# A change to a kernel

A Trainium2 kernel in raw Bass. Each change is traced through the code before it is run; then its result is given, and at the end why.

## The inputs

From the reference program:

~~~python
D_MODEL = 1024
BATCH = 1
SEQ = 256
DEPTH = 2
N_A_LAYERS = DEPTH // 2
N_B_LAYERS = DEPTH - N_A_LAYERS
CHUNK = 128
A_EXPAND = 2
A_WIDTH = A_EXPAND * D_MODEL
A_GROUPS = 16
A_GROUP_DIM = A_WIDTH // A_GROUPS
HEAD_DIM = 64
N_Q_HEADS = D_MODEL // HEAD_DIM
N_KV_HEADS = max(1, N_Q_HEADS // 8)
Q_PER_KV = N_Q_HEADS // N_KV_HEADS
B_WIDTH = N_Q_HEADS * HEAD_DIM
KV_WIDTH = N_KV_HEADS * HEAD_DIM
WINDOW = 128
ROPE_THETA = 10000.0
EPS = 1e-5
N_MIXERS = 2
N_RET_LAYERS = (DEPTH + 1) // 2
N_MLA_LAYERS = DEPTH // 2
DN_ALPHA = (2.0 * DEPTH) ** 0.25
DN_BETA = (8.0 * DEPTH) ** -0.25
LN_EPS = 1e-5
ROPE_BASE = 10000.0
RET_HEADS = 4
RET_DK = D_MODEL // RET_HEADS
RET_DV = 2 * RET_DK
RET_HK = RET_HEADS * RET_DK
RET_HV = RET_HEADS * RET_DV
RET_IN = 2 * RET_HK + 2 * RET_HV
RET_CHUNK = 128
MLA_HEADS = 8
MLA_NOPE = 128
MLA_ROPE = 64
MLA_VDIM = 128
MLA_Q_RANK = 384
MLA_KV_RANK = 256
MLA_IN = MLA_Q_RANK + MLA_KV_RANK + MLA_ROPE
MLA_QBLOCK = 128
PEER_HEADS = 8
def setup_inputs(seed=0):
    out = dict(first_inputs(seed))
    for name, value in second_inputs(seed + 1).items():
        if name != "x":
            out[name + "_2"] = value
    return out
def setup_inputs(seed=0):
    import zlib
    import numpy as np
    out = dict(_drawn_inputs(seed))
    spreads = {}
    factors = {'a_norm_g': 5.345,
     'a_ln_g': 8.0,
     'a_ln_b': 8.0,
     'a_bs': 8.0,
     'kv_norm_g': 8.0,
     'b_kv': 4.573,
     'b_norm_g': 8.0,
     'b_bq': 8.0,
     'b_sinks': 3.894,
     'ret_gn_g_2': 8.0,
     'ret_gn_b_2': 8.0,
     'mla_q_norm_2': 8.0,
     'mla_kv_norm_2': 8.0,
     'peer_u_2': 2.94}
    for name, (base, spread) in spreads.items():
        noise = np.random.default_rng([zlib.crc32(name.encode()), seed]).standard_normal(out[name].shape)
        drawn = base * np.exp(spread * noise) if base else spread * noise
        out[name] = __import__('jax').numpy.asarray(drawn.astype(out[name].dtype))
    for name, factor in factors.items():
        out[name] = (out[name] * factor).astype(out[name].dtype)
    return out
~~~

## The kernel

This version passes the check below. Parts that the changes do not touch are left out, as marked.

~~~python
from contextlib import ExitStack
import numpy as np
import concourse.bass as bass
from concourse import mybir
P = 128
T = 256
NB = T // P
D = 1024
DC = D // P
W_A = 2048
RING = 2
SPLIT = 4
GATED = 28
# ... lines 14 to 19 left out
PK_H, NKEYS, TOPK = 8, 128, 16
# ... lines 21 to 45 left out
def attention_stages(name):
    return [(f"{name}_{kind}{k}", 1) for kind, k in attention_order(name)]
X_STAGES = [
# ... lines 49 to 56 left out
def first_index(stages):
    at, out = 0, {}
    for name, n in stages:
        out[name] = at
        at += n
    return out, at
SLAB0, N_SLABS = first_index(SLAB_STAGES)
X0, _ = first_index(X_STAGES)
# ... lines 65 to 72 left out
def tiles_before(slab):
    return sum(1 for name, count in SLAB_STAGES for n in range(count)
               if gives_tile(name, n) and SLAB0[name] + n < slab and (SLAB0[name] + n) % 4 == slab % 4)
# ... lines 76 to 82 left out
def build(nc, h_kept, slabs, x_in, cols_in, rows_in, ws_in, keys_in, pos_row, pos_col, rope_in, diff_in, out):
    f32, u32, i32 = mybir.dt.float32, mybir.dt.uint32, mybir.dt.int32
    f32r = mybir.dt.float32r
    ALU, ACT, AX = mybir.AluOpType, mybir.ActivationFunctionType, mybir.AxisListType
    ctx = ExitStack()
    with ctx:
        def sb(name, shape, dt=f32):
            return ctx.enter_context(nc.sbuf_tensor(name, shape, dt))
        made = {}
        def sem(name):
            if name not in made:
                made[name] = ctx.enter_context(nc.semaphore(name))
            return made[name]
        def twin(name, shape, dt, other):
            return nc.alloc_sbuf_tensor_at(name, shape, dt, offset=other)
        def here():
            return (nc.sbuf_base + 31) // 32 * 32
        big_at = here()
        big = sb("big", [P, NKEYS * T])
# ... lines 102 to 109 stand in the diff
        ident = sb("ident", [P, P])
        iota = sb("iota", [P, P])
        picksT = sb("picksT", [P, 3, T])
        cols = sb("cols", [P, N_COLS])
        rope_row = sb("rope_row", [P, NB, 2, 32])
        st = sb("st", [P, 8, 6])
        mv = sb("mv", [P, 8, 2])
        rstd = sb("rstd", [P, 8])
        mx = sb("mx", [P, 32])
        negm = sb("negm", [P, 32])
# ... lines 120 to 126 stand in the diff
                return a
            names = "abcd"[:len(shape)]
            return a.rearrange(f"p ({' '.join(names)}) -> p {' '.join(names)}",
                               **dict(zip(names[1:], shape[1:])))
        def area(off, *shape):
            return shaped(big[:, off:off + int(np.prod(shape))], shape)
        def area_r(name, off, *shape):
            return shaped(twin(name, [P, int(np.prod(shape))], f32r, big_at + 4 * off)[:, :], shape)
        def col(name, i):
            return cols[:, COL0[name] + i:COL0[name] + i + 1]
        def bc(ap, axis, n):
            shape = list(ap.shape)
            shape.insert(axis, n)
# ... lines 140 to 150 left out
        hKV_hi = area_r("hKV_hi", 26624, DC, T)
        hKV_lo = area_r("hKV_lo", 17152, DC, T)
# ... lines 153 to 164 left out
        B_qT = area(5888, DC, T)
# ... lines 166 to 170 left out
        B_gT = area(21248, DC, T)
        B_yT = area(23296, DC, T)
        B_yh = area_r("B_yh", 0, DC, T)
        B_yl = area_r("B_yl", 2048, DC, T)
# ... lines 175 to 205 left out
        M_oTh = area_r("M_oTh", 21248, DC, T)
        M_oTl = area_r("M_oTl", 25856, DC, T)
# ... lines 208 to 211 left out
        K_eq = area(28672, PK_H, TOPK, TOPK)
        keysT = area(28672, 16, NKEYS)
        K_top = area(30720, 16, TOPK)
        K_iu = area(30976, 16, TOPK).bitcast(u32)
        K_if = area(31232, 16, TOPK)
        K_ts = area(31488, PK_H, TOPK)
        K_pu = area(31616, PK_H, TOPK).bitcast(u32)
        K_au = area(31744, PK_H, TOPK).bitcast(u32)
        K_af = area(31872, PK_H, TOPK)
        K_sum = mx[:, 0:PK_H]
        K_ungated = big[:, GATED * 512:]
        assert GATED * 512 <= 22528 and GROUPS == 2 * 32 and GATED + 32 <= 64
# ... lines 224 to 229 stand in the diff
        slab_loaded = [[sem(f"slab_loaded{i}_{half}") for half in range(2)] for i in range(RING)]
        hi_ready = sem("hi_ready")
        split_ready = sem("split_ready")
        half_done = sem("half_done")
        g_free = [sem(f"g_free{i}") for i in range(4)]
        x_full = sem("x_full")
        x_free = [sem(f"x_free{i}") for i in range(4)]
        dve_step, act_step, pool_step = sem("dve_step"), sem("act_step"), sem("pool_step")
        block = ctx.enter_context(nc.Block())
        def fours(eng, n):
            if n % 4 or n < 8:
                for j in range(n):
                    yield j, j
            else:
                with eng.Fori(0, n // 4) as it:
                    for j in range(4):
                        yield j, it * 4 + j
        def at(n, size):
            return bass.ds(n * size, size) if not isinstance(n, int) else slice(n * size, (n + 1) * size)
# ... lines 249 to 251 left out
        def x_tile(eng, stage, i):
            x = X0[stage] + i
            eng.wait_ge(x_full, x + 1)
            return X[x % 4], x_free[x % 4]
        def x_read(eng, stage, i=None):
            tiles = range(max(0, XTILES[stage] - 4), XTILES[stage]) if i is None else [i]
            for k in tiles:
                x = X0[stage] + k
                eng.wait_ge(x_free[x % 4], x // 4 + 1)
        def g_tile(eng, stage, j, n):
            s = SLAB0[stage] + j
            eng.wait_ge(half_done, n * 2 + 2 * (SLAB0[stage] + 1))
            return G[s % 4], g_free[s % 4]
        def w_tile(eng, stage, g, b):
# ... lines 266 to 268 left out
            else:
                eng.wait_ge(half_done, 2 * (SLAB0[stage] + WIDE[stage] * (g + 1)))
            return G[s % 4], g_free[s % 4]
        def g_read(eng, stage):
            for n in range(max(0, SLABS[stage] - 4), SLABS[stage]):
                if gives_tile(stage, n):
                    s = SLAB0[stage] + n
                    eng.wait_ge(g_free[s % 4], tiles_before(s) + 1)
# ... lines 277 to 281 left out
        def _(sp):
# ... lines 283 to 289 left out
            with sp.Fori(1, N_SLABS // RING) as it:
                for j in range(RING):
                    for half in range(2):
                        sp.wait_ge(split_ready, it * (2 * RING) + (2 * (j - RING) + half + 1))
                        load(j, half, slabs[bass.ds(it * RING + j, 1)].rearrange("a p n -> (a p) n"))
# ... lines 295 to 304 left out
        def _(pe):
            def rounds(n):
# ... lines 307 to 309 left out
                else:
                    with pe.Fori(0, n // 4) as it:
                        for j in range(4):
                            yield j, it
            def half_ready(s, r, half):
                pe.wait_ge(split_ready, r * 8 + (2 * s + half + 1))
                return 2 * (s % 2) + half
            def bank_free(s, r):
                before = tiles_before(s)
                if before or not isinstance(r, int) or r:
                    pe.wait_ge(g_free[s % 4], r + before)
            def triple(out, stationary, moving, start, stop):
                (a_hi, a_lo), (b_hi, b_lo) = stationary, moving
                nc.tensor.matmul(out, a_hi, b_hi, start=start, stop=False, skip_group_check=True)
                nc.tensor.matmul(out, a_hi, b_lo, start=False, stop=False, skip_group_check=True)
                return nc.tensor.matmul(out, a_lo, b_hi, start=False, stop=stop, skip_group_check=True)
            def wide_half(stage, g, p, half, src, blocks):
                q = 2 * ((SLAB0[stage] + g * WIDE[stage] + p) % 2) + half
                for i in range(2):
                    c = 4 * p + 2 * half + i
                    for b in blocks:
                        last = triple(G[wide_slab(stage, g, b) % 4][:, :],
                                      [x[:, c, b * P:(b + 1) * P] for x in src],
                                      [x[:, q, i * 512:(i + 1) * 512] for x in (w_hi, w_lo)],
                                      c == 0, c == 4 * WIDE[stage] - 1)
                return last
            def project_wide(stage, src, ready=None, first=0):
                per, groups = WIDE[stage], SLABS[stage] // WIDE[stage]
                def inputs_ready(g, p, half):
                    half_ready(SLAB0[stage] + g * per + p, 0, half)
                    if ready is not None:
                        pe.wait_ge(ready, 2 * p + half + 1)
                for g in range(first, groups):
# ... lines 343 to 345 left out
                    for p in range(per - 2 if tail else per):
                        for half in range(2):
                            inputs_ready(g, p, half)
                            wide_half(stage, g, p, half, src, range(NB)).then_inc(half_done, 1)
                    if tail:
# ... lines 351 to 355 left out
                        for p in (per - 2, per - 1):
                            for half in range(2):
                                wide_half(stage, g, p, half, src, [1]).then_inc(half_done, 1)
            def lead_wide(stage, src, transpose_second, second_ready):
                bank_free(wide_slab(stage, 0, 0), 0)
                for p in range(2):
                    for half in range(2):
                        half_ready(SLAB0[stage] + p, 0, half)
# ... lines 364 to 368 left out
                for p in range(2):
                    for half in range(2):
                        wide_half(stage, 0, p, half, src, [1]).then_inc(half_done, 1)
            def project_slab(s, r, src, k, rows):
                hi, lo = src
                bank_free(s, r)
                bank = G[s % 4]
                for half in range(2):
                    q = half_ready(s, r, half)
                    kh = (k + 1) // 2
                    for i in range(kh if half == 0 else k - kh):
                        c = half * kh + i
                        for a in range(2):
                            act = [x[:, c, a * P:(a + 1) * P] if rows else x[:, c, :] for x in src]
                            w = [x[:, q, i * 256:(i + 1) * 256] if rows else x[:, q, i * 256 + a * P:i * 256 + (a + 1) * P]
                                 for x in (w_hi, w_lo)]
                            last = triple(bank[:, a * T:(a + 1) * T], act if rows else w, w if rows else act,
                                          c == 0 and a == 0, c == k - 1)
                    last.then_inc(half_done, 1)
            def row_block(s, src, b, half):
                q = 2 * (s % 2) + half
                for i in range(4):
                    c = 4 * half + i
                    last = triple(G[s % 4][:, b * T:(b + 1) * T], [x[:, c, b * P:(b + 1) * P] for x in src],
                                  [x[:, q, i * 256:(i + 1) * 256] for x in (w_hi, w_lo)],
                                  c == 0 and b == 0, c == DC - 1)
                return last
            def lead_rows(stage, src, transpose_second, second_ready):
                for s in (SLAB0[stage], SLAB0[stage] + 1):
                    bank_free(s, 0)
                    for half in range(2):
                        half_ready(s, 0, half)
                        row_block(s, src, 0, half)
                    if s == SLAB0[stage]:
                        transpose_second()
                second_ready()
# ... lines 405 to 410 stand in the diff
                    project_slab(s0 + j, r, src, k, rows)
            def project_rows(stage, src, k):
                project(stage, src, k, True)
            def project_cols(stage, src, k):
                project(stage, src, k, False)
            def x_begin(stage, i):
                x = X0[stage] + i
                if x >= 4:
                    pe.wait_ge(x_free[x % 4], x // 4)
                return X[x % 4]
            def transpose_rows(stage, src, chunks=DC, tiles=None):
                for i in range(XTILES[stage]) if tiles is None else tiles:
                    tile = x_begin(stage, i)
# ... lines 424 to 440 left out
            def attention(name, scores, transposes, values):
                for kind, k in attention_order(name):
                    stage = f"{name}_{kind}{k}"
# ... lines 444 to 458 left out
            hT = (hT_hi, hT_lo)
# ... lines 460 to 463 left out
            lead_wide("a_v", hT, lambda: transpose_block("a_tr", xs, "xs_a", 1), lambda: block_taken("a_tr", 1))
            project_wide("a_v", hT, first=1)
            project_cols("a_u", hT, DC)
# ... lines 467 to 476 left out
            project_cols("a_g", hT, DC)
# ... lines 478 to 480 left out
            lead_wide("b_q", hT, lambda: transpose_block("b_tr", xs, "xs_b", 1), lambda: pe.wait_ge(sem("b_rest"), 4))
            project_wide("b_q", hT, first=1)
            x_read(pe, "b_tr")
            project_rows("b_kv", (hKV_hi, hKV_lo), DC)
            project_cols("b_g", hT, DC)
# ... lines 486 to 526 left out
            lead_wide("r_v", hT, lambda: transpose_block("r_tr", h, "h_b", 1), lambda: block_taken("r_tr", 1))
            project_wide("r_v", hT, first=1)
            project_cols("r_qk", hT, DC)
            project_slab(SLAB0["r_g"], 0, hT, DC, False)
# ... lines 531 to 548 left out
            for n in (1, 2):
                project_slab(SLAB0["r_g"] + n, 0, hT, DC, False)
            for n in range(3, 8):
                project_slab(SLAB0["r_g"] + n, 0, hT, DC, False)
# ... lines 553 to 556 left out
            def experts(l):
# ... lines 558 to 560 left out
                project_cols(f"pq{l}", hT, DC)
# ... lines 562 to 564 left out
                    tile = x_begin(f"p_s{l}", i)
                    for a in range(4):
                        hc = 4 * (i % 4) + a
                        last = nc.tensor.matmul(tile[:, a * P:(a + 1) * P], K_q[:, hc, (i // 4) * P:(i // 4 + 1) * P],
                                                keysT[:, hc, :], start=True, stop=True)
                    last.then_inc(x_full, 1)
                project(f"u{l}", hT, DC, False, count=GATED)
                for b in range(NB):
                    pe.wait_ge(sem(f"picks{l}"), b + 1)
                    tile = x_begin(f"p_kt{l}", b)
                    for a in range(3):
                        last = nc.tensor.transpose(tile[:, a * P:(a + 1) * P], picks[:, b, a, :], ident[:, :])
                    last.then_inc(x_full, 1)
# ... lines 578 to 584 stand in the diff
                            pe.wait_ge(sem(f"hot1_{l}"), it * 8 + (2 * j + g + 1))
                            pe.wait_ge(sem(f"hot2_{l}"), it * 8 + (2 * j + g + 1))
                            for q in range(4):
                                last = nc.tensor.matmul(X[gate_bank(l, g)][:, q * P:(q + 1) * P], hot[:, 1, g, q, :],
# ... lines 589 to 595 stand in the diff
                def v_tile(j, a, i, start, stop):
                    b, d = i // 2, i % 2
                    act = [x[:, (2 * j + a) % 4, b * P:(b + 1) * P] for x in hT]
                    w = [x[:, 2 * ((s0 + j) % 2) + a, d * 512:(d + 1) * 512] for x in (w_hi, w_lo)]
                    return triple(X[(y0 + i) % 4][:, :], act, w, start, stop)
                def v_slab(j, r, first):
                    for a in range(2):
                        half_ready(s0 + j, r, a)
                        pe.wait_ge(sem(f"gated_split{l}"), r * 8 + (2 * j + a + 1))
                        for i in range(4):
                            last = v_tile(j, a, i, first and a == 0, False)
                        last.then_inc(half_done, 1)
                for j in range(4):
                    v_slab(j, 0, j == 0)
                with pe.Fori(1, 15) as it:
                    for j in range(4):
                        v_slab(j, it, False)
                for j in range(2):
                    v_slab(j, 15, False)
                for b in range(NB):
                    for j, a in ((2, 0), (2, 1), (3, 0), (3, 1)):
                        final = (j, a) == (3, 1)
                        if b == 0:
                            half_ready(s0 + j, 15, a)
# ... lines 620 to 624 left out
                        if b == 1 and not final:
                            last.then_inc(half_done, 1)
                pe.wait_ge(x_full, y0 + 4)
                pe.sem_inc(half_done, 1)
# ... lines 629 to 631 left out
            lead_rows("m_in", hT, lambda: transpose_block("m_tr", h, "h_ffn0", 1), lambda: block_taken("m_tr", 1))
            project_slab(SLAB0["m_in"] + 2, 0, hT, DC, True)
# ... lines 634 to 642 left out
            def half_used(stage, i):
                pe.wait_ge(x_full, X0[stage] + i + 1)
                pe.sem_inc(half_done, 1)
            for j in range(SLABS["m_q"]):
                for half in range(2):
                    q = half_ready(SLAB0["m_q"] + j, 0, half)
                    stage, i = ("m_qr", half) if j == 0 else ("m_qn", 2 * (j - 1) + half)
                    tile = x_begin(stage, i)
                    for c in range(3):
                        for a in range(2):
                            o = tile[:, a * T:(a + 1) * T]
                            if j == 0:
                                last = triple(o, [x[:, c, a * P:(a + 1) * P] for x in cT],
                                              [x[:, q, c * T:(c + 1) * T] for x in (w_hi, w_lo)],
                                              c == 0 and a == 0, c == 2)
                            else:
                                last = triple(o, [x[:, q, c * T + a * P:c * T + (a + 1) * P] for x in (w_hi, w_lo)],
# ... lines 660 to 662 left out
            for j in range(SLABS["m_kv"]):
                for half in range(2):
                    q = half_ready(SLAB0["m_kv"] + j, 0, half)
                    for a in range(2):
                        i = 4 * j + 2 * half + a
                        tile = x_begin("m_kv", i)
                        for c in range(2):
                            w0 = (2 * a + c) * T
                            k_w = [x[:, q, w0:w0 + P] for x in (w_hi, w_lo)]
                            v_w = [x[:, q, w0 + P:w0 + T] for x in (w_hi, w_lo)]
# ... lines 673 to 707 left out
        def _(act):
# ... lines 709 to 721 left out
            def split_half(s, half, r=0):
# ... lines 723 to 725 left out
                if n >= 0:
                    act.wait_ge(half_done, r * 8 + (n + 1))
                nc.scalar.activation(w_hi[:, 2 * j + half, :], ring[j][:, half * 1024:(half + 1) * 1024],
# ... lines 729 to 732 left out
            def slabs_of(stage, first=0, count=None):
                count = SLABS[stage] if count is None else count
                s0 = SLAB0[stage] + first
                if count % 4 or count < 8:
                    for j in range(count):
                        yield j, first + j
                        if s0 + j + RING < N_SLABS:
                            split(s0 + j + RING)
                else:
                    with act.Fori(0, count // 4) as it:
                        for j in range(4):
                            yield j, it * 4 + (first + j)
                            split(s0 + j + RING, it)
            def only_split(stage, first=0, count=None):
                for _ in slabs_of(stage, first, count):
# ... lines 748 to 754 left out
            def round_block(stage, to, b, g=None, done=None, after=None):
                for i in range(2):
                    tile, _ = x_tile(act, stage, 2 * b + i)
# ... lines 758 to 767 left out
            def seam(stage, name, following, first=None):
                s0 = SLAB0[following] if following else None
                only_split(stage, SLABS[stage] // 4 * 4 - 4 if stage[0] == "v" else 0,
                           2 if stage[0] == "v" else SLABS[stage] - 2)
                if following:
                    split_half(s0, 0)
                root_block(name, 0)
                if following:
                    split_half(s0, 1)
                    split_half(s0 + 1, 0)
                    split_half(s0 + 1, 1)
# ... lines 779 to 781 left out
            def round_T(stage, to, scale=None, tiles=4):
                for i in range(tiles):
                    tile, _ = x_tile(act, stage, i)
# ... lines 785 to 796 left out
            def take_cols(stage, dst, func=ACT.Copy, every=1, first=0, count=None):
                for j, n in slabs_of(stage, first, count):
                    if j % every == 0:
                        tile, free = g_tile(act, stage, (first + j) % 4, n)
                        nc.scalar.activation(flat(dst)[:, at(n, 512)], tile[:, :], func).then_inc(free, 1)
# ... lines 802 to 816 left out
            def take_rows(stage, dst, every=1):
                for j, n in slabs_of(stage):
                    if j % every == 0:
                        tile, free = g_tile(act, stage, j, n)
                        nc.scalar.activation(dst[:, :, at(n, 256)], tile[:, :].rearrange("p (b n) -> p b n", b=NB),
                                             ACT.Copy).then_inc(free, 1)
            def attention(name, sinks, from_psum=None, round_to=None):
                for kind, k in attention_order(name):
                    stage = f"{name}_{kind}{k}"
# ... lines 826 to 842 left out
                    elif round_to is not None:
                        tile, _ = x_tile(act, stage, 0)
# ... lines 845 to 851 left out
            round_block("a_tr", hT_hi, 0, "a_g")
            split_half(1, 0)
            split_half(1, 1)
            round_block("a_tr", hT_hi, 1, "a_g")
# ... lines 856 to 879 left out
            for i in range(8):
                s = SLAB0["a_g"] + i
                act.wait_ge(half_done, 2 * (s + 1))
                nc.scalar.activation(G[s % 4][:, :], G[s % 4][:, :], ACT.Silu).then_inc(sem("a_silu"), 1)
                split(s + RING)
                act.wait_ge(sem("a_times"), i + 1)
                nc.scalar.activation(flat(A_yh[:, 2 * i:2 * i + 2, :]), G[s % 4][:, :], ACT.Copy
                                     ).then_inc(sem("a_rounded"), 1)
            def keep_residual(b):
                for g in range(2):
                    s = wide_slab("a_out", g, b)
                    act.wait_ge(sem("xs_b"), 2 * b + g + 1)
                    nc.scalar.activation(h[:, b, g * 512:(g + 1) * 512], G[s % 4][:, :], ACT.Copy).then_inc(g_free[s % 4], 1)
            seam("a_out", "b", "b_q", lambda: (keep_residual(0), round_block("b_tr", hT_hi, 0, "b_g")))
            keep_residual(1)
            round_block("b_tr", hT_hi, 1, "b_g")
# ... lines 896 to 908 left out
            seam("b_out", "fin", "r_v", lambda: round_block("r_tr", hT_hi, 0))
            round_block("r_tr", hT_hi, 1)
# ... lines 911 to 924 left out
            for n in range(3, 8):
                take_cols("r_g", R_g, ACT.Silu, first=n, count=1)
                for i in (2 * n - 6, 2 * n - 5) if n < 6 else (n,):
                    act.wait_ge(sem("r_times"), i + 1)
                    x = X0["r_yt"] + i
                    nc.scalar.activation(flat(R_yh[:, 2 * i:2 * i + 2, :]), X[x % 4][:, :], ACT.Copy
                                         ).then_inc(sem("r_rounded"), 1)
            seam("r_out", "mix0", "pq0", lambda: round_block("p_tr0", hT_hi, 0))
            def experts(l):
                round_block(f"p_tr{l}", hT_hi, 1)
# ... lines 935 to 942 left out
                def gelus(first, count):
                    for j, n in slabs_of(f"u{l}", first, count):
                        tile, free = g_tile(act, f"u{l}", j, n)
                        nc.scalar.activation(big[:, at(n, 512)], tile[:, :], ACT.Gelu).then_inc(free, 1)
                gelus(0, 12)
                for b, slabs_until in enumerate((24, GATED)):
                    act.wait_ge(sem(f"top{l}"), b + 1)
                    nc.scalar.activation(picks[:, b, 2, :], picks[:, b, 2, :], ACT.Exp).then_inc(sem(f"gates{l}"), 1)
                    gelus(12 if b == 0 else 24, slabs_until - (12 if b == 0 else 24))
                x_read(act, f"p_kt{l}")
                act.wait_ge(sem(f"h_kept{l}"), 16)
                w0 = X0[f"p_w{l}"]
                def hot1(g, group):
                    act.wait_ge(x_full, group + (w0 - 1))
                    for q in range(3):
                        last = nc.scalar.activation(hot[:, 0, g, q, :], iota[:, :], ACT.Abs,
                                                    bias=picksT[:, 0, bass.ds(group * 4 + q, 1)], scale=-1.0)
                    last.then_inc(sem(f"distance{l}"), 1)
                    act.wait_ge(sem(f"distance{l}"), group + 1)
# ... lines 962 to 969 stand in the diff
                        hot1(0, it * 8 + 2 * j)
                        hot1(1, it * 8 + (2 * j + 1))
                        gelu_in_place(j, it * 4 + (GATED + j))
                        split(s0 + j + RING, it)
                act.wait_ge(x_full, w0 + GROUPS)
                act.dma_start(h[:, :, :], h_kept.rearrange("(b p) d -> p b d", p=P)).then_inc(sem(f"h_back{l}"), 16)
                for n in range(GATED + 32, 64):
                    if n == 63:
                        act.wait_ge(half_done, 2 * SLAB0[f"v{l}"] - 1)
                        x_read(act, f"p_w{l}")
                        for j in range(4):
                            nc.scalar.activation(hT_hi[:, j, :], big[:, at(j, T)], ACT.Copy).then_inc(sem(f"gated_hi{l}"), 1)
                    gelu_in_place(n % 4, n)
# ... lines 983 to 987 left out
                if l == 0:
                    seam("v0", "ffn0", "m_in", lambda: round_block("m_tr", hT_hi, 0))
# ... lines 990 to 992 left out
            round_block("m_tr", hT_hi, 1)
# ... lines 994 to 1015 left out
            seam("m_out", "mix1", "pq1", lambda: round_block("p_tr1", hT_hi, 0))
            experts(1)
        @block.vector
        def _(dve):
            taken = [0]
            def link(ins):
                taken[0] += 1
                ins.then_inc(dve_step, 1)
                dve.wait_ge(dve_step, taken[0])
            V = nc.vector
            def stats(name, rows, centered, gathered=None, middle=None):
# ... lines 1027 to 1041 left out
                if centered:
                    V.tensor_scalar(rstd[:, 0:n], mv[:, 0:n, 1], EPS, None, ALU.add).then_inc(sem(f"var_{name}"), 1)
                else:
                    link(V.tensor_tensor(rstd[:, 0:n], mv[:, 0:n, 0], mv[:, 0:n, 0], ALU.mult))
                    V.scalar_tensor_tensor(rstd[:, 0:n], rstd[:, 0:n], EPS, mv[:, 0:n, 1], ALU.add,
                                           ALU.add).then_inc(sem(f"var_{name}"), 1)
# ... lines 1048 to 1051 left out
            def variance(name, b, centered):
                link(V.bn_aggr(mv[:, b, :], st[:, 2 * b:2 * b + 2, :].rearrange("p a b -> p (a b)")))
                mean, var, r = mv[:, b, 0:1], mv[:, b, 1:2], rstd[:, b:b + 1]
                if centered:
                    V.tensor_scalar(r, var, EPS, None, ALU.add).then_inc(sem(f"var_{name}"), 1)
                else:
                    link(V.tensor_scalar(r, mean, mean, EPS, ALU.mult, ALU.add))
                    V.tensor_scalar(r, r, var, None, ALU.add).then_inc(sem(f"var_{name}"), 1)
# ... lines 1060 to 1064 left out
            def norm_block(name, tiles, w, b, between=None):
# ... lines 1066 to 1068 left out
                for g, (tile, _) in enumerate(tiles):
# ... lines 1070 to 1073 left out
                for g, (tile, free) in enumerate(tiles):
                    V.scalar_tensor_tensor(half_row(h, b, g), tile, rstd[:, b:b + 1], w[:, 1, g * 512:(g + 1) * 512],
                                           ALU.mult, ALU.add).then_inc(sem(f"h_{name}"), 1)
                    dve.wait_ge(sem(f"h_{name}"), 2 * b + g + 1)
                    dve.sem_inc(free, 1)
# ... lines 1079 to 1112 left out
            def rotate(x, n, table, tmp, done):
# ... lines 1114 to 1123 left out
                V.tensor_tensor(x2, t[2], t[3], ALU.add).then_inc(done, 1)
            def attention(name, sinks, prepare, take_values):
                def maximum(k):
                    s, row = units[name][k]
                    m = slice(row, row + s.shape[1])
                    link(V.tensor_reduce(mx[:, m], prepare(k), AX.X, ALU.max))
# ... lines 1130 to 1136 left out
                def normalize(k):
                    s, row = units[name][k]
                    m = slice(row, row + s.shape[1])
                    if sinks:
                        dve.wait_ge(sem(f"exp_{name}"), k + 1)
                        link(V.tensor_tensor(rsum[:, m], rsum[:, m], esink[:, m], ALU.add))
# ... lines 1143 to 1157 left out
            hT = (hT_hi, hT_lo)
# ... lines 1159 to 1169 left out
            for b in range(NB):
                rest_block("a_tr", *hT, b, "a_g")
# ... lines 1172 to 1178 left out
            link(V.tensor_scalar(R_a[:, 1, :], R_a[:, 0, :], 1.0 / (2 * np.pi), 12582912.0, ALU.mult, ALU.add))
            link(V.tensor_scalar(R_a[:, 1, :], R_a[:, 1, :], 12582912.0, None, ALU.subtract))
            src = 0
            for part in (6.28125, 0.0019350051879882812, 3.019916050561733e-07):
                link(V.scalar_tensor_tensor(R_a[:, 2, :], R_a[:, 1, :], -part, R_a[:, src, :], ALU.mult, ALU.add))
                src = 2
            link(V.tensor_scalar(R_a[:, 3, :], R_a[:, 2, :], np.pi / 2, None, ALU.add))
            link(V.tensor_scalar(R_a[:, 1, :], R_a[:, 3, :], np.pi, -2 * np.pi, ALU.is_gt, ALU.mult))
            link(V.tensor_tensor(R_a[:, 3, :], R_a[:, 3, :], R_a[:, 1, :], ALU.add))
# ... lines 1188 to 1190 left out
            V.tensor_scalar(R_lg[:, 1, :], R_lg[:, 0, :], -1.0, 1.0, ALU.mult, ALU.add).then_inc(sem("one_minus"), 1)
            dve.wait_ge(sem("one_minus"), 1)
            link(V.tensor_scalar(R_lg[:, 3, :], R_lg[:, 1, :], -1.0, None, ALU.add))
            link(V.tensor_scalar(R_lg[:, 4, :], R_lg[:, 3, :], 0.0, None, ALU.is_equal))
            link(V.tensor_tensor(R_lg[:, 3, :], R_lg[:, 3, :], R_lg[:, 4, :], ALU.add))
# ... lines 1196 to 1198 left out
            link(V.tensor_tensor(R_lg[:, 5, :], R_lg[:, 5, :], R_lg[:, 4, :], ALU.add))
# ... lines 1200 to 1212 left out
            for b in range(NB):
                last = V.tensor_tensor(A_v[:, b, :], A_v[:, b, :], A_lnb, ALU.add)
            last.then_inc(sem("vn_ready"), 1)
            g_read(dve, "a_u")
            for i in range(8):
                tile, free = x_tile(dve, "a_sv", i)
                y = A_y[:, 2 * i:2 * i + 2, :].rearrange("p a (b t) -> p a b t", b=NB)
                V.tensor_tensor(y, tile[:, :].rearrange("p (a b t) -> p a b t", a=2, b=NB),
                                bc(A_bs[:, 2 * i:2 * i + 2, :], 2, NB), ALU.add).then_inc(free, 1)
# ... lines 1222 to 1225 left out
            for i in range(8):
# ... lines 1227 to 1229 left out
                V.tensor_tensor(G[s % 4][:, :], G[s % 4][:, :], flat(A_y[:, two, :]), ALU.mult).then_inc(sem("a_times"), 1)
                dve.wait_ge(sem("a_rounded"), i + 1)
                V.tensor_tensor(flat(A_yl[:, two, :]), G[s % 4][:, :], flat(A_yh[:, two, :]), ALU.subtract
                                ).then_inc(sem("a_y_ready"), 1)
                dve.wait_ge(sem("a_y_ready"), i + 1)
                dve.sem_inc(g_free[s % 4], 1)
            def add_part(stage, alpha, g, b):
                tile, free = w_tile(dve, stage, g, b)
                link(V.scalar_tensor_tensor(tile[:, :], half_row(h, b, g), alpha, tile[:, :], ALU.mult, ALU.add))
# ... lines 1239 to 1242 left out
            def normed(tiles, b):
                for g, (tile, _) in enumerate(tiles):
# ... lines 1245 to 1252 left out
            rest_block("b_tr", *hT, 0, "b_g", done="b_rest")
            inverse_root("b", 1)
            normed(tiles, 1)
            rest_block("b_tr", *hT, 1, "b_g", done="b_rest")
# ... lines 1257 to 1260 left out
            for i in range(4):
# ... lines 1262 to 1264 left out
                link(V.tensor_tensor(part, tile[:, :], B_bq[:, g * 512:(g + 1) * 512], ALU.add))
                dve.sem_inc(free, 1)
# ... lines 1267 to 1269 left out
            tile, free = g_tile(dve, "b_kv", 0, 0)
            V.tensor_tensor(B_kv, tile[:, :].rearrange("p (b n) -> p b n", b=NB), bc(B_bkv, 1, NB),
                            ALU.add).then_inc(free, 1)
# ... lines 1273 to 1284 left out
            def b_masked(k):
                s, _ = units["b"][k]
                n, keys = s.shape[1:]
                tile, free = x_tile(dve, f"b_s{k}", 0)
                V.scalar_tensor_tensor(s, tile[:, :].rearrange("p (a k) -> p a k", a=n), DH ** -0.5,
                                       bc(B_mask[:, T - keys:], 1, n), ALU.mult, ALU.add).then_inc(free, 1)
# ... lines 1291 to 1302 left out
            def final_norm(tiles, b):
                inverse_root("fin", b)
                for g, (tile, free) in enumerate(tiles):
# ... lines 1306 to 1308 left out
                    dve.sem_inc(free, 1)
# ... lines 1310 to 1316 left out
            rest_block("r_tr", *hT, 0)
            final_norm(tiles, 1)
            rest_block("r_tr", *hT, 1)
            dve.wait_ge(sem("diff_loaded"), 16)
            for i in range(RET_H):
                link(V.tensor_scalar(R_D[:, i, :], R_diff[:, 0, :], R_lg[:, 5, i:i + 1], None, ALU.mult))
                V.scalar_tensor_tensor(R_D[:, i, :], R_diff[:, 1, :], R_lg[:, 5, 4 + i:5 + i], R_D[:, i, :], ALU.mult,
                                       ALU.add).then_inc(sem("decay_arg"), 1)
            dve.wait_ge(sem("rotary_ready"), 1)
            for i in range(8):
                tile, free = g_tile(dve, "r_qk", i, i)
# ... lines 1328 to 1332 left out
                dve.wait_ge(free, tiles_before(s) + 1)
                V.tensor_tensor(R_qk[:, 2 * i, :], R_tmp[:, 0, 0:T], R_tmp[:, 1, T:], ALU.subtract)
                link(V.tensor_tensor(R_qk[:, 2 * i + 1, :], R_tmp[:, 0, T:], R_tmp[:, 1, 0:T], ALU.add))
            dve.sem_inc(sem("r_qk_ready"), 8)
# ... lines 1337 to 1346 left out
            V.tensor_scalar(rstd[:, 0:8], mv[:, 0:8, 1], EPS, None, ALU.add).then_inc(sem("var_gn"), 1)
# ... lines 1348 to 1352 left out
            def r_rest(i):
                x, two = X0["r_yt"] + i, slice(2 * i, 2 * i + 2)
                dve.wait_ge(sem("r_rounded"), i + 1)
                V.tensor_tensor(flat(R_yl[:, two, :]), X[x % 4][:, :], flat(R_yh[:, two, :]), ALU.subtract
                                ).then_inc(sem("r_y_ready"), 1)
                dve.wait_ge(sem("r_y_ready"), i + 1)
                dve.sem_inc(x_free[x % 4], 1)
            for i in range(8):
                s = SLAB0["r_g"] + i
                tile, free = x_tile(dve, "r_yt", i)
                for a in range(2):
                    c, half = 2 * i + a, tile[:, a * T:(a + 1) * T]
                    last = V.tensor_scalar(half, half, col("gn_g", c), col("gn_b", c), ALU.mult, ALU.add)
                link(last)
                dve.wait_ge(g_free[s % 4], tiles_before(s) + 1)
# ... lines 1368 to 1389 left out
            def experts(l):
                for b in range(NB):
                    rest_block(f"p_tr{l}", *hT, b)
                for b in range(NB):
# ... lines 1394 to 1398 left out
                    link(V.tensor_tensor(K_cand.rearrange("p n (a b) -> p n a b", a=16), bc(tops[:, :, 0, :], 3, 16),
                                         bc(tops[:, :, 1, :], 2, 16), ALU.add))
# ... lines 1401 to 1403 left out
                    for c, (op, amount) in enumerate([(ALU.logical_shift_right, 4), (ALU.bitwise_and, 15)]):
# ... lines 1405 to 1408 left out
                        link(V.tensor_reduce(picks[:, b, c, :].rearrange("p (n k) -> p n k", k=TOPK), K_eq, AX.X, ALU.add))
# ... lines 1410 to 1413 left out
                for b in range(NB):
                    gate = picks[:, b, 2, :].rearrange("p (n k) -> p n k", k=TOPK)
                    dve.wait_ge(sem(f"gates{l}"), b + 1)
                    link(V.tensor_reduce(K_sum, gate, AX.X, ALU.add))
# ... lines 1418 to 1428 left out
                for n in range(GATED - 4, GATED):
                    s = SLAB0[f"u{l}"] + n
                    dve.wait_ge(g_free[s % 4], tiles_before(s) + 1)
                dve.wait_ge(sem(f"h_kept{l}"), 16)
                w0 = X0[f"p_w{l}"]
                experts_by_token = big[:, :].rearrange("p (i t) -> p i t", t=T)
                counting = X[(w0 + 2) % 4][:, 0:P]
                link(V.tensor_copy(counting, iota[:, :]))
                def hot2(g, group):
                    dve.wait_ge(x_full, group + (w0 - 1))
                    V.tensor_scalar(hot[:, 0, g, 3, :], counting, picksT[:, 0, bass.ds(group * 4 + 3, 1)], None,
                                    ALU.is_equal)
                    for q in range(4):
                        t = bass.ds(group * 4 + q, 1)
# ... lines 1443 to 1454 stand in the diff
                    t = bass.ds(it * 32 + 4 * (2 * j + g), 4)
                    V.tensor_tensor(experts_by_token[:, :, t], X[gate_bank(l, g)][:, :].rearrange("p (q i) -> p i q", q=4),
                                    experts_by_token[:, :, t], ALU.mult).then_inc(x_free[x % 4], 1)
                with dve.Fori(0, 8) as it:
# ... lines 1459 to 1478 stand in the diff
                    V.tensor_copy(hT_hi[:, j, :], x).then_inc(sem(f"gated_hi{l}"), 1)
                    dve.wait_ge(sem(f"gated_hi{l}"), key + 1)
                    V.tensor_tensor(hT_lo[:, j, :], x, hT_hi[:, j, :], ALU.subtract).then_inc(sem(f"gated_split{l}"), 1)
                def rest_of_weights(j, it):
                    slot = (s0 + j // 2) % RING
                    dve.wait_ge(hi_ready, it * 4 + (2 * s0 + j + 1))
                    V.tensor_tensor(w_lo[:, 2 * slot + j % 2, :], ring[slot][:, (j % 2) * 1024:(j % 2 + 1) * 1024],
                                    w_hi[:, 2 * slot + j % 2, :], ALU.subtract).then_inc(split_ready, 1)
                dve.wait_ge(split_ready, 2 * (s0 + RING))
                with dve.Fori(1, 32) as it:
                    for j in range(4):
                        dve.wait_ge(half_done, it * 4 + (2 * s0 + j - 3))
                        gated(j, it * 4 + j)
                        rest_of_weights(j, it)
                dve.wait_ge(sem(f"h_back{l}"), 16)
                dve.wait_ge(sem("lnw_loaded"), 16 * (5 if l == 0 else 9))
                def add_experts(b):
                    tiles = []
                    for d in range(2):
                        tile, free = x_tile(dve, f"p_y{l}", 2 * b + d)
                        link(V.scalar_tensor_tensor(tile[:, :], half_row(h, b, d), ALPHA, tile[:, :], ALU.mult, ALU.add))
# ... lines 1500 to 1504 left out
                norm_block(f"ffn{l}", add_experts(1), ffn_w, 1,
                           (lambda: rest_block("m_tr", *hT, 0)) if l == 0 else None)
            experts(0)
            rest_block("m_tr", *hT, 1)
# ... lines 1509 to 1523 left out
            for i in range(2):
                tile, free = x_tile(dve, "m_qr", i)
                link(V.tensor_copy(M_qr[:, :, i * 256:(i + 1) * 256], tile[:, :].rearrange("p (b n) -> p b n", b=NB)))
                dve.sem_inc(free, 1)
# ... lines 1528 to 1536 left out
            def m_unit(k):
                tile, _ = x_tile(dve, f"m_s{k}", 0)
# ... lines 1539 to 1546 left out
        def _(pool):
            taken = [0]
            def link(ins):
                taken[0] += 1
                ins.then_inc(pool_step, 1)
                pool.wait_ge(pool_step, taken[0])
# ... lines 1553 to 1558 left out
            def split(first, last):
                def one(s, r):
                    j = s % 2
                    for half in range(2):
                        pool.wait_ge(hi_ready, r * 8 + (2 * s + half + 1))
                        Q.tensor_tensor(w_lo[:, 2 * j + half, :], ring[j][:, half * 1024:(half + 1) * 1024],
                                        w_hi[:, 2 * j + half, :], ALU.subtract).then_inc(split_ready, 1)
                n = (last - first) // 4
                if n > 1:
                    with pool.Fori(0, n) as it:
                        for j in range(4):
                            one(first + j, it)
# ... lines 1571 to 1584 left out
            pool.wait_ge(half_done, 2 * SLAB0["b_q"])
# ... lines 1586 to 1592 left out
            pool.wait_ge(half_done, 2 * SLAB0["m_in"])
# ... lines 1594 to 1598 left out
def kernel(**inputs):
# ... lines 1600 to 1603 left out
    def halves(s):
        n, _, k, width = s.shape
# ... lines 1606 to 1610 left out
    def slabs_of(w):
        k, n = w.shape
        chunks = min(DC, k // P)
# ... lines 1614 to 1675 left out
    rows = np.concatenate([row_parts[name].ravel() for name, _ in ROWS])[None, :]
# ... lines 1677 to 1697 left out
~~~

## The check

Each version is built for the chip and then run in the instruction-level simulator with its race detector on. The run must end, and the outputs must be finite and agree with the reference within bounds. A version can fail by a data race, a semaphore race, a deadlock, NaN or inf, wrong values, a read of memory that it has not written, or a refusal by the build. The simulator fills memory that was never written with NaN and refuses most reads of bytes that still belong to an earlier tile.

## Change 1, to the kernel above

~~~diff
--- before.py
+++ after.py
@@ -102,8 +102,8 @@
         ring = [sb(f"ring{i}", [P, 2048]) for i in range(RING)]
         w_hi = sb("w_hi", [P, SPLIT, 1024], f32r)
         w_lo = sb("w_lo", [P, SPLIT, 1024], f32r)
-        hT_hi = sb("hT_hi", [P, DC, T], f32r)
-        hT_lo = sb("hT_lo", [P, DC, T], f32r)
+        hT_both = sb("hT_both", [P, DC, 2, T], f32r)
+        hT_hi, hT_lo = hT_both[:, :, 0, :], hT_both[:, :, 1, :]
         h_at = here()
         h = sb("h", [P, NB, D])
         hot = twin("hot", [P, 2, 2, 4, NKEYS], f32, h_at)
@@ -120,7 +120,8 @@
         rsum = sb("rsum", [P, 32])
         esink = sb("esink", [P, 32])
         rden = sb("rden", [P, 32])
-        G = [ctx.enter_context(nc.psum_tensor(f"G{i}", [P, 512], f32)) for i in range(4)]
+        GG = [ctx.enter_context(nc.psum_tensor(f"GG{i}", [P, 2, 512], f32)) for i in range(2)]
+        G = [GG[1][:, 1, :], GG[0][:, 0, :], GG[0][:, 1, :], GG[1][:, 0, :]]
         X = [ctx.enter_context(nc.psum_tensor(f"X{i}", [P, 512], f32)) for i in range(4)]
         def shaped(a, shape):
             if len(shape) == 1:
@@ -224,6 +225,8 @@
         picks = picksT[:, :, :].rearrange("p a t -> p (a t)").rearrange("p (b a k) -> p b a k", b=NB, a=3)
         def gate_bank(l, g):
             return (X0[f"p_w{l}"] + g) % 4
+        def gelu_bank(l, j, n):
+            return GG[(j + 1) % 2][:, 0, :] if isinstance(n, int) and n == 63 else X[(X0[f"p_w{l}"] + 3) % 4][:, :]
         units = {"b": [(B_s0[:, 4 * i:4 * i + 4, :], 4 * i) for i in range(4)]
                       + [(B_s1[:, 2 * i:2 * i + 2, :], 16 + 2 * i) for i in range(8)],
                  "m": [(M_s[:, 2 * i:2 * i + 2, :], 2 * i) for i in range(MLA_H)]}
@@ -405,6 +408,20 @@
                 for s in (SLAB0[stage], SLAB0[stage] + 1):
                     for half in range(2):
                         row_block(s, src, 1, half).then_inc(half_done, 1)
+            def project_pair(s, r, bank):
+                before = s - 2
+                pe.wait_ge(g_free[before % 4], r + (tiles_before(before) + 1))
+                for half in range(2):
+                    q = half_ready(s, r, half)
+                    for i in range(4):
+                        c = 4 * half + i
+                        for a in range(2):
+                            w = [x[:, q, i * 256 + a * P:i * 256 + (a + 1) * P] for x in (w_hi, w_lo)]
+                            nc.tensor.matmul(bank[:, a, :], w[0], hT_both[:, c, :, :].rearrange("p s t -> p (s t)"),
+                                             start=c == 0, stop=False, skip_group_check=True)
+                            last = nc.tensor.matmul(bank[:, a, 0:T], w[1], hT_hi[:, c, :], start=False,
+                                                    stop=c == DC - 1, skip_group_check=True)
+                    last.then_inc(half_done, 1)
             def project(stage, src, k, rows, count=None):
                 s0, n = SLAB0[stage], SLABS[stage] if count is None else count
                 for j, r in rounds(n):
@@ -578,7 +595,7 @@
                 s0, w0 = SLAB0[f"u{l}"] + GATED, X0[f"p_w{l}"]
                 with pe.Fori(0, 8) as it:
                     for j in range(4):
-                        project_slab(s0 + j, it, hT, DC, False)
+                        project_pair(s0 + j, it, GG[j % 2])
                         for g in range(2):
                             x = w0 + 2 * j + g
                             pe.wait_ge(x_free[(x - 2) % 4], it * 2 + ((x - 2) // 4 + 1))
@@ -589,7 +606,7 @@
                                                         hot[:, 0, g, q, :], start=True, stop=True)
                             last.then_inc(x_full, 1)
                 for n in range(GATED + 32, 64):
-                    project_slab(SLAB0[f"u{l}"] + n, 0, hT, DC, False)
+                    project_pair(SLAB0[f"u{l}"] + n, 0, GG[n % 2])
                 s0, y0 = SLAB0[f"v{l}"], X0[f"p_y{l}"]
                 for i in range(4):
                     pe.wait_ge(x_free[(y0 + i) % 4], (y0 + i) // 4)
@@ -962,8 +979,9 @@
                     nc.scalar.activation(hot[:, 0, g, 0:3, :], hot[:, 0, g, 0:3, :], ACT.Relu, bias=1.0,
                                          scale=-1.0).then_inc(sem(f"hot1_{l}"), 1)
                 def gelu_in_place(j, n):
-                    tile, _ = g_tile(act, f"u{l}", j, n)
-                    nc.scalar.activation(tile[:, :], tile[:, :], ACT.Gelu).then_inc(sem(f"gelu{l}"), 1)
+                    act.wait_ge(sem(f"summed{l}"), n + (1 - GATED))
+                    total = gelu_bank(l, j, n)
+                    nc.scalar.activation(total, total, ACT.Gelu).then_inc(sem(f"gelu{l}"), 1)
                 s0 = SLAB0[f"u{l}"] + GATED
                 with act.Fori(0, 8) as it:
                     for j in range(4):
@@ -1443,12 +1461,17 @@
                         last = V.tensor_scalar(hot[:, 1, g, q, :], counting, picksT[:, 1, t], picksT[:, 2, t],
                                                ALU.is_equal, ALU.mult)
                     last.then_inc(sem(f"hot2_{l}"), 1)
-                def times_gelu(j, n, r):
+                def add_cross(j, n, r):
                     s = SLAB0[f"u{l}"] + GATED + j
+                    dve.wait_ge(half_done, n * 2 + 2 * (SLAB0[f"u{l}"] + 1))
+                    V.tensor_reduce(gelu_bank(l, j, n).rearrange("p (a t) -> p a t", a=2),
+                                    GG[j % 2][:, :, :].rearrange("p a (s t) -> p a t s", s=2), AX.X, ALU.add
+                                    ).then_inc(sem(f"summed{l}"), 1)
+                    dve.wait_ge(sem(f"summed{l}"), n + (1 - GATED))
+                    dve.sem_inc(g_free[s % 4], 1)
+                def times_gelu(j, n):
                     dve.wait_ge(sem(f"gelu{l}"), n + (1 - GATED))
-                    V.tensor_tensor(big[:, at(n, 512)], G[s % 4][:, :], big[:, at(n, 512)], ALU.mult
-                                    ).then_inc(g_free[s % 4], 1)
-                    dve.wait_ge(g_free[s % 4], r + (tiles_before(s) + 1))
+                    link(V.tensor_tensor(big[:, at(n, 512)], gelu_bank(l, j, n), big[:, at(n, 512)], ALU.mult))
                 def times_gates(j, g, it):
                     x = w0 + 2 * j + g
                     dve.wait_ge(x_full, it * 8 + (x + 1))
@@ -1459,20 +1482,23 @@
                     for j in range(4):
                         for g in range(2):
                             hot2(g, it * 8 + (2 * j + g))
+                        add_cross(j, it * 4 + (GATED + j), it)
                         for g in range(2):
                             x = w0 + 2 * j + g - 2
                             dve.wait_ge(x_free[x % 4], it * 2 + (x // 4 + 1))
-                        times_gelu(j, it * 4 + (GATED + j), it)
+                        times_gelu(j, it * 4 + (GATED + j))
                         for g in range(2):
                             times_gates(j, g, it)
                 x_read(dve, f"p_w{l}")
                 for j in range(63 - GATED - 32):
-                    times_gelu(j, GATED + 32 + j, 8)
+                    add_cross(j, GATED + 32 + j, 8)
+                    times_gelu(j, GATED + 32 + j)
                 for key in range(4):
                     dve.wait_ge(sem(f"gated_hi{l}"), key + 1)
                     V.tensor_tensor(hT_lo[:, key, :], big[:, at(key, T)], hT_hi[:, key, :], ALU.subtract
                                     ).then_inc(sem(f"gated_split{l}"), 1)
-                times_gelu(63 - GATED - 32, 63, 8)
+                add_cross(63 - GATED - 32, 63, 8)
+                times_gelu(63 - GATED - 32, 63)
                 s0 = SLAB0[f"v{l}"]
                 def gated(j, key):
                     x = big[:, at(key, T)]
~~~

### Trace

1. Hunks in the diff's order.
 - hT_hi and hT_lo become views of one `hT_both` of [P, 8, 2, 256], with the same bytes in total.
 - The four G banks become views of two 2-bank tensors: G0=GG1[1], G1=GG0[0], G2=GG0[1], G3=GG1[0].
 - `gelu_bank` is new: X[(w0+3)%4], or GG[(j+1)%2] bank 0 when n is 63.
 - `project_pair` is new on PE. It replaces `project_slab` for u slabs 28 to 63.
 - ACT's `gelu_in_place` waits on the new `summed` and works in `gelu_bank`.
 - `add_cross` is new on DVE. `times_gelu` drops its g_free increment and wait and uses `link` instead.
 - The DVE loop and tail call `add_cross` before `times_gelu`.

2. Operands of `project_pair`. The moving operand is `hT_both[:, c, :, :]` flattened to 512 columns: hi in 0:256, lo in 256:512. The output `bank[:, a, :]` is 512 fp32, exactly one 2 KiB bank, which the Trainium skill's PSUM page gives as the most one matmul may write. Columns 0:256 collect w_hi·h_hi + w_lo·h_hi and columns 256:512 collect w_hi·h_lo. Halves a=0 and a=1 sit in different banks, so `start=c == 0` for a=1 does not clear the bits of a=0. Both column ranges get bits from the first matmul, so the second accumulates. The three products match `triple`.

3. Is the bank reuse safe? `before = s - 2`. For j=0 PE waits for slab 26's g_free and for j=1 for slab 27's. The G permutation puts (G1,G2) in GG0 and (G3,G0) in GG1. If s0%4 is 0, slabs 24..27 occupy G0..G3, so GG0 holds slabs 25, 26 and GG1 holds 27, 24. ACT frees these in order through `gelus`, so slab 26's count covers 25, and 27's covers 24. The value of SLAB0 mod 4 is in left-out lines. For j=2 PE waits for g_free of j=0, which DVE raises after `summed`, so the reduce has finished reading. For it=1, j=0, `before` is s0-2 with r=1: its threshold is one above that of it=0, reached by j=2 of it=0. This closes, given the slab base.

4. `add_cross` waits `n * 2 + 2 * (SLAB0 + 1)`: for n=28 that is both halves of slab 28. It reads [P, 2, 256, 2] across two banks and writes [P, 2, 256] fp32 into one bank. There is one PSUM tensor input, and fp32 writes to PSUM are legal for VectorE. Summing s adds hi and cross columns, the intended total. `summed` is awaited at n-27, so 1 for n=28 and 36 for n=63, matching 32 trips plus four tail calls.

5. Is X[(w0+3)%4] otherwise in use? Gates use w0 and w0+1, and `counting` uses w0+2. The bank w0+3 formerly held p_kt's second tile if p_kt directly precedes p_w; its reader is in left-out lines, though ACT's `x_read(act, "p_kt")` shows it is freed by another party. After the loop, p_y uses all four X banks. PE's first `v_tile` follows a wait on `gated_split` ≥ 1, which DVE raises after slabs 60, 61 and 62. Slab 63 uses GG[(3+1)%2]=GG0 bank 0 in both ACT (`n % 4` = 3) and DVE (63-60 = 3), away from p_y. GG0's last slab is 62, already reduced. The bank choice is sound.

6. Can PE and DVE stall one another? PE does pair j, then gate matmuls that need `times_gates` of j-1. DVE does hot2, `add_cross(j)`, the x_free waits for j-1, `times_gelu(j)`, `times_gates(j)`. `add_cross(j)` needs only pair j; ACT's gelu needs `summed` and comes after hot1 for the same groups. No cycle appears on the printed lines.

7. `times_gelu` now ends in `link(V.tensor_tensor(big[:, at(n, 512)], ...))`. What does `link` wait for? It is printed whole: `taken[0] += 1`, `ins.then_inc(dve_step, 1)`, `dve.wait_ge(dve_step, taken[0])`. `taken` is a Python count, advanced as the code is built. The call sits inside `with dve.Fori(0, 8) as it`, whose `it` is a run-time value: indices go through `bass.ds`, and `at` tests `isinstance(n, int)`. The body is built once and run eight times.

8. Let L be `taken` before the loop. The four links in the body wait for L+1, L+2, L+3, L+4.
 - Trip 0: dve_step climbs from L to L+4, and each wait really waits for its own instruction.
 - Trip 1, j=0: dve_step is already L+4 and the wait asks L+1. It passes at once, before slab 32's multiply completes.
 - Trip 4: dve_step starts at L+16, with waits L+1..L+4 still.
 - Trip 7: it starts at L+28.
 The removed lines waited on `r + (tiles_before(s) + 1)`, which moved with the trip. The loop now has no such wait for this write.

9. Does something else order the next instruction? Directly after comes `times_gates(j, 0, it)`. It waits on x_full `it * 8 + (x + 1)`, raised by PE's gate matmul for that group. That matmul follows hot1, hot2 and x_free of earlier groups; none depends on `times_gelu(j)`. The gelu wait comes before the multiply, and g_free is raised before it too. Nothing else covers the completion.

10. Do they touch the same bytes? `times_gelu` at it=1, j=0 writes big columns 32*512 to 33*512, that is expert rows 64 and 65 for all 256 tokens. `times_gates` at it=1, j=0, g=0 reads and writes `experts_by_token[:, :, t]` for tokens 32..35 in all 128 expert rows, rows 64 and 65 included. It is a read after write and a write after write on the same bytes. The Trainium skill's VectorE page states that its drain does not make a same-engine read-after-write safe and that AWS's compiler treats one as needing a semaphore. So the pair is unordered on every trip from 1 on.

11. After the loop the counter stays 28 short: dve_step is L+32 while `taken` is L+4. Later links, such as those of slabs 60..62 and the expert sums in `add_experts`, ask for values already passed. In `add_experts` a linked PSUM update is thus left unprotected as well. Slab 62's wait no longer holds by itself. No wait asks for more than arrives, so this cannot hang.

12. Forecast: the bank layout, matmul arithmetic and `summed` handshake hold on the printed lines. The certain fault is the fixed `dve_step` threshold inside the DVE loop, first met at it=1, j=0 between slab 32's multiply and the gate multiply on `big`. It should be reported as a data race. Wrong values could follow, but the detector sees the missing order first. All increments of dve_step come from one queue, so a semaphore race is the less likely name.

Verdict before the run: it fails with a data race (chance of passing: 5 in 100).

### Result

The version failed with a data race.

~~~text
RaceCondition: Single-core race (core 0)
READ(big) without proper synchronization with prior op WRITE(big) which is DVE instruction #824, but this READ is only synchronized with DVE instructions through #823.
Prior Instruction I-10661 : DVE TensorTensor out=[dt.float32@big_set:R[DVE_tmp_10666][[32768, 128], [1, 512]]] in=[dt.float32@X2_set:[[512, 128], [1, 512]], dt.float32@big_set:R[DVE_tmp_10666][[32768, 128], [1, 512]]] op=AluOpType.mult  update:S[dve_step]++1
Current Instruction I-10672 : DVE TensorTensor out=[dt.float32@big_set:R[DVE_tmp_10677][[32768, 128], [256, 128], [1, 4]]] in=[dt.float32@X3_set:[[512, 128], [1, 128], [128, 4]], dt.float32@big_set:R[DVE_tmp_10677][[32768, 128], [256, 128], [1, 4]]] op=AluOpType.mult  update:S[x_free3]++1
~~~

## Trying a fix

Steps 7 to 10 found this fault. Write I-10661, from X2 and raising dve_step, is `times_gelu`; read I-10672, from X3 and raising x_free3, is `times_gates`. DVE is ordered only through #823, one short of #824. The repair needs a threshold that moves with `n`.

~~~diff
--- before.py
+++ after.py
@@ -1472,5 +1472,7 @@
                 def times_gelu(j, n):
                     dve.wait_ge(sem(f"gelu{l}"), n + (1 - GATED))
-                    link(V.tensor_tensor(big[:, at(n, 512)], gelu_bank(l, j, n), big[:, at(n, 512)], ALU.mult))
+                    V.tensor_tensor(big[:, at(n, 512)], gelu_bank(l, j, n), big[:, at(n, 512)], ALU.mult
+                                    ).then_inc(sem(f"multiplied{l}"), 1)
+                    dve.wait_ge(sem(f"multiplied{l}"), n + (1 - GATED))
                 def times_gates(j, g, it):
                     x = w0 + 2 * j + g
~~~

The new count rises once per slab, and DVE waits for 1 at slab 28 up to 36 at slab 63, so every multiply completes before the gate multiply or the next reduce into the same bank. `dve_step` again matches `taken` after the loop. Two more semaphores are needed, and the total in use rests on left-out lines. A hidden fault in the tail or in the second expert layer is the remaining risk, but the printed bank handovers look ordered. Chance of passing: 87 in 100.

The patched version passed the check.

The pass confirms that a count moving with `n` closes the reported race and that no other fault showed; the patched version was not run on a chip. The patch cures the fault and keeps the change whole, giving up only two semaphores. That they fit is now shown; the forecast had left their total to left-out lines.

## Why change 1 failed

A wait inside a run-time loop for an increment that each trip makes anew, on a count that is not reset, needs a threshold that moves with the trip. That follows from the code of `link` and `Fori`. That something beyond the automatic drain is needed here, such as a wait or an explicit drain, fits the Trainium skill's VectorE page: the automatic drain does not make a same-engine read after write safe. Before the change, the multiply's own `g_free` increment and the wait for `r + (tiles_before(s) + 1)` protected these lines.

On a chip the required order is missing. Whether this strided pair reads stale bytes was not run. After the first layer's loop each `link` is 28 short, so `dve.sem_inc(free, 1)` after the linked `M_qr` copy, for example, may release its bank early, which a chip does not forgive.

The trace in hindsight. Steps 7 to 10 decided it, for the true cause. Step 4 is false in "matching 32 trips plus four tail calls": the loop has 8 trips of 4 calls, 32 calls, and the total 36 stands. Step 11's second fault follows from the printed code, though no message showed it; the patched version has no `link` in that loop, so it lacks it. The patched version keeps the bank layout, `project_pair` and the `summed` handshake of steps 2 to 6, so those doubts close for the simulator only. Step 3's slab base and step 5's `p_kt` reader rested on left-out lines.

To carry over. When a change puts a helper that waits for a build-time count inside a run-time loop, evaluate its wait on the second trip and after the loop, and, where each trip raises the count and nothing resets it, check that the threshold moves with the loop index.
